# A change to a kernel

A Trainium2 kernel in Tile. Each change is traced through the code before it is run; then its result is given, and at the end why.

## The inputs

From the reference program:

~~~python
D_MODEL = 1024
BATCH = 1
SEQ = 512
DEPTH = 1
GRID_W = 64
CTX_LEN = 256
N_MIX_GROUPS = 4
D_GROUP = D_MODEL // N_MIX_GROUPS
D_MIX = N_MIX_GROUPS * D_GROUP
A_HEADS = 4
A_QK = 32
A_V = D_GROUP // A_HEADS
Q_BLOCK = 128
ROPE_BASE = 10000.0
B_HEADS = 4
B_DIM = D_GROUP // B_HEADS
WIN_R = 8
WIN_C = 16
POOL_SIZES = (2, 4, 8, 16)
POOL_CH = D_GROUP // len(POOL_SIZES)
HY_CH = D_GROUP
HY_ORDER = 2
HY_SHORT = 3
HY_BANDS = 16
HY_EMB = 1 + 2 * HY_BANDS
HY_HIDDEN = 64
HY_SIN_FREQ = 1.0
HY_MIN_DECAY = math.log(1e-2) / 1.5
HY_MAX_DECAY = math.log(1e-2) / 0.3
D_IN = 2 * A_HEADS * 2 * A_QK + A_HEADS * A_V + 3 * B_HEADS * B_DIM + D_GROUP + (HY_ORDER + 1) * HY_CH
N_EXPERTS = 16
N_EXPERT_GROUPS = 4
TOPK_GROUPS = 1
TOP_K = 2
D_EXPERT = 512
EPS = 1e-6
kernel_name = 'hybrid_diffusion_parallel_heads_moe'
F32 = jnp.float32
_drawn_inputs = setup_inputs
def setup_inputs(seed: int = 0) -> dict:
    key = jax.random.key(seed)
    ks = iter(jax.random.split(key, 40))
    def nrm(shape, s):
        return s * jax.random.normal(next(ks), shape, F32)
    return {
        'x': nrm((BATCH, SEQ, D_MODEL), 1.0),
        'c': nrm((BATCH, D_MODEL), 1.0),
        'ctx': nrm((BATCH, CTX_LEN, D_MODEL), 1.0),
        'c_ctx': nrm((D_MODEL,), 1.0),
        'norm1_g': 1.0 + nrm((DEPTH, D_MODEL), 0.1),
        'norm2_g': 1.0 + nrm((DEPTH, D_MODEL), 0.1),
        'ada_w': nrm((DEPTH, D_MODEL, 6 * D_MODEL), 0.5 * D_MODEL ** -0.5),
        'ada_b': nrm((DEPTH, 6 * D_MODEL), 0.02),
        'w_in': nrm((DEPTH, D_MODEL, D_IN), D_MODEL ** -0.5),
        'w_out': nrm((DEPTH, D_MIX, D_MODEL), D_MIX ** -0.5),
        'a_lambda': nrm((DEPTH, 4, A_QK), 0.1),
        'a_subln_g': 1.0 + nrm((DEPTH, A_V), 0.1),
        'b_rpb': nrm((DEPTH, B_HEADS, 2 * WIN_R - 1, 2 * WIN_C - 1), 0.1),
        'pool_w': nrm((DEPTH, len(POOL_SIZES), POOL_CH, POOL_CH), POOL_CH ** -0.5),
        'pool_scale': 1.0 + nrm((DEPTH, D_GROUP), 0.1),
        'hy_short_w': nrm((DEPTH, HY_SHORT, (HY_ORDER + 1) * HY_CH), 0.5),
        'hy_short_b': nrm((DEPTH, (HY_ORDER + 1) * HY_CH), 0.02),
        'hy_f_w1': nrm((DEPTH, HY_EMB, HY_HIDDEN), HY_EMB ** -0.5),
        'hy_f_b1': nrm((DEPTH, HY_HIDDEN), 0.1),
        'hy_f_w2': nrm((DEPTH, HY_HIDDEN, HY_HIDDEN), HY_HIDDEN ** -0.5),
        'hy_f_b2': nrm((DEPTH, HY_HIDDEN), 0.1),
        'hy_f_w3': nrm((DEPTH, HY_HIDDEN, HY_ORDER * 2 * HY_CH), HY_HIDDEN ** -0.5),
        'hy_f_b3': nrm((DEPTH, HY_ORDER * 2 * HY_CH), 0.1),
        'hy_skip': nrm((DEPTH, HY_ORDER, HY_CH), 0.5),
        'router_w': nrm((D_MODEL, N_EXPERTS), D_MODEL ** -0.5),
        'router_b': nrm((N_EXPERTS,), 0.01),
        'moe_w1': nrm((DEPTH, N_EXPERTS, D_MODEL, D_EXPERT), D_MODEL ** -0.5),
        'moe_w3': nrm((DEPTH, N_EXPERTS, D_MODEL, D_EXPERT), D_MODEL ** -0.5),
        'moe_w2': nrm((DEPTH, N_EXPERTS, D_EXPERT, D_MODEL), D_EXPERT ** -0.5),
        'final_g': 1.0 + nrm((D_MODEL,), 0.1),
    }
def setup_inputs(seed=0):
    import zlib
    import numpy as np
    out = dict(_drawn_inputs(seed))
    spreads = {}
    factors = {'a_lambda': 8.0, 'b_rpb': 32.416, 'a_subln_g': 3.203, 'pool_scale': 3.227}
    for name, (base, spread) in spreads.items():
        noise = np.random.default_rng([zlib.crc32(name.encode()), seed]).standard_normal(out[name].shape)
        drawn = base * np.exp(spread * noise) if base else spread * noise
        out[name] = jnp.asarray(drawn.astype(out[name].dtype))
    for name, factor in factors.items():
        out[name] = (out[name] * factor).astype(out[name].dtype)
    return out
~~~

## The kernel

This version passes the check below. Parts that the changes do not touch are left out, as marked.

~~~python
import math
from contextlib import ExitStack
import concourse.bass as bass
import concourse.tile as tile
from concourse import mybir
from concourse._compat import with_exitstack
F32 = mybir.dt.float32
F32R = mybir.dt.float32r
I32 = mybir.dt.int32
AF = mybir.ActivationFunctionType
ALU = mybir.AluOpType
AX = mybir.AxisListType
PSUM = bass.MemoryType.PSUM
DRAM = bass.MemoryType.DRAM
S = 512
CTX = 256
D = 1024
NE = 16
EPS = 1e-6
ND, ND_LO = 2, 2
NS = NE + ND
NX = 8
NSM = 8
BIG = 1.0e30
TWO_PI_INV = 1.0 / (2.0 * math.pi)
MAGIC = 12582912.0
PI_A = 6.28125
PI_B = 0.0019350051879882812
PI_C = 3.0199159819567e-07
PI_MAX = 3.1415925
C_ID, C_ROT, C_BONE, C_ONES, C_LT = 0, 128, 256, 384, 512
C_IOTA = 640
C_TOK = 768
C_BEF = 772
C_VAL = 788
C_KEY = 796
NC_A = 812
OOB = 1024.0
HALF = 0.49609375
W_WIN = (0, 8, 24, 32)
@with_exitstack
def tile_hybrid_block(ctx, tc, ins, out):
    nc = tc.nc
    V, A, G, T, SY = nc.vector, nc.scalar, nc.gpsimd, nc.tensor, nc.sync
    def open_pool(name, side=None, space=None):
        st = ExitStack()
        kw = {"space": space} if space is not None else {"reuse_waits": "tile"}
        if side is not None:
            kw["side"] = side
        return st.enter_context(tc.tile_pool(name=name, bufs=1, **kw)), st
    def classes(pool, *sizes):
        def get(shape, dt, name, bufs=None):
            n = 4 * math.prod(shape[1:])
            for size, cnt in sizes:
                if n <= size:
                    return pool.tile(shape, dt, tag=f"c{size}", name=name, bufs=cnt)
            raise ValueError(name)
        return get
    def f(ap):
        return ap.bitcast(F32)
    def split(hi, lo, src, eng=None):
        A.copy(hi, src)
        (eng or V).tensor_sub(lo, src, f(hi))
    def mm3(ps, a, b, start, stop):
        T.matmul(ps, a[0], b[0], start=start, stop=False)
        T.matmul(ps, a[0], b[1], start=False, stop=False)
        T.matmul(ps, a[1], b[0], start=False, stop=stop)
    cst, _s = open_pool("cst", "left")
    ctx.enter_context(_s)
    rawp, _s = open_pool("rawp", "left")
    ctx.enter_context(_s)
    wsp, _s = open_pool("wsp", "left")
    ctx.enter_context(_s)
    dr = ctx.enter_context(tc.tile_pool(name="dr", bufs=1, space=DRAM))
    NRAW, NWH = 2, 2
    class Weights:
        def __init__(self, srcs, ahead=2, tags=("raw",)):
            self.srcs, self.ahead, self.tags = srcs, ahead, tags
            self.raw, self.hi, self.n = {}, {}, 0
        def load(self, upto):
            for i in range(len(self.raw), min(upto, len(self.srcs))):
                tag = self.tags[i % len(self.tags)]
                pool = rawp if tag == "raw" else wsp
                t = pool.tile([128, 2048], F32, tag=tag, name="raw", bufs=2)
                SY.dma_start(t, self.srcs[i][0])
                self.raw[i] = t
        def split(self, upto):
            for i in range(len(self.hi), min(upto, len(self.srcs))):
                self.load(i + 1)
                if not self.srcs[i][1]:
                    self.hi[i] = None
                    continue
                hi = wsp.tile([128, 2048], F32R, tag="wh", name="wh", bufs=NWH)
                lo = wsp.tile([128, 2048], F32R, tag="wl", name="wl", bufs=NWH)
                split(hi, lo, self.raw[i], self.srcs[i][1])
                self.hi[i] = [hi, lo]
        def next(self):
            self.n += 1
            return self.get(self.n - 1)
        def get(self, i):
            self.load(i + 1 + self.ahead)
            self.split(i + 1)
            if self.hi[i] is None:
                return self.raw[i]
            return self.hi[i]
    def run(g):
        for _ in g:
            pass
    def weave_n(main, fill):
        for n in main:
            for _ in range(n):
                next(fill, None)
        run(fill)
    def weave_part(main, fill):
        for n in main:
            for _ in range(n):
                next(fill, None)
    def chain(*gs):
        for g in gs:
            yield from g
    ca = cst.tile([128, NC_A], F32, name="ca")
# ... lines 122 to 131 left out
    vec = cst.tile([128, ins["vec"].shape[1]], F32, name="vec")
# ... lines 133 to 138 left out
    cvec = cst.tile([128, 8, 2], F32, name="cvec")
    SY.dma_start(cvec, ins["cc"])
    w1s = cst.tile([33, 64], F32, name="w1s")
    G.dma_start(w1s, ins["hw1"])
    w2s = cst.tile([64, 66], F32, name="w2s")
    G.dma_start(w2s, ins["hw2"])
    epsb = cst.tile([128, 1], F32, name="epsb")
    V.memset(epsb, EPS)
    xd, cd = ins["x"], ins["ctx"]
    kspec = dr.tile([2, 2, 128, 4, 256], F32, name="kspec")
    qd = dr.tile([2, 256, 512], F32, name="qd")
    kd = dr.tile([2, 256, 768], F32, name="kd")
    bqd = dr.tile([128, 2, 512], F32, name="bqd")
    bkd = dr.tile([128, 2, 768], F32, name="bkd")
    bvd = dr.tile([768, 256], F32, name="bvd")
    avd = dr.tile([768, 256], F32, name="avd")
    mixd = dr.tile([4, 128, 2, 2, 512], F32, name="mixd")
    rowd = dr.tile([4, 1024], F32, name="rowd")
    xld = dr.tile([512, 1024], F32, name="xld")
    hld = dr.tile([512, 1024], F32, name="hld")
    psx, psx_s = open_pool("psx", None, PSUM)
    pst, pst_s = open_pool("pst", None, PSUM)
    def xbank(name, shape=(128, 512)):
        return psx.tile(list(shape), F32, tag="x", name=name, bufs=2)
    def jbank(name, shape=(128, 512)):
        return psx.tile(list(shape), F32, tag="j", name=name, bufs=2)
    def tbank(name, shape=(128, 512)):
        return pst.tile(list(shape), F32, tag="t", name=name, bufs=2)
# ... lines 167 to 169 left out
    hT = [[htp.tile([128, 4, 512], F32R, name=f"ht{q}{i}") for i in range(2)] for q in range(2)]
    hC = [htp.tile([128, 8, 256], F32R, name=f"hc{q}") for q in range(2)]
    dftp, dftp_s = open_pool("dftp", "left")
    t1, t1_s = open_pool("t1", "right")
    def rstd_of(dst, ssq, n):
        A.activation(dst, ssq, AF.Sqrt, scale=1.0 / n, bias=epsb)
        V.reciprocal(dst, dst)
    def load_x(src, nt):
        xs = []
        for j in range(nt):
            t = t1.tile([128, 1024], F32, tag="xin", name="xin", bufs=6)
            SY.dma_start(t, src[j * 128:(j + 1) * 128, :])
            xs.append(t)
        return xs
    def norm_x(xs):
        nt = len(xs)
        rs = t1.tile([128, nt], F32, name=f"rs{nt}")
        for j in range(nt):
            s1 = t1.tile([128, 1024], F32, tag="xsq", name="xsq", bufs=1)
            A.activation(s1, xs[j], AF.Square, accum_out=rs[:, j:j + 1])
        rstd_of(rs, rs, 1024.0)
        for j in range(nt):
            V.tensor_scalar_mul(xs[j], xs[j], rs[:, j:j + 1])
    fp, fp_s = open_pool("fp", "left")
    fw = classes(fp, (1024, 1), (2048, 6), (4096, 7), (8192, 1))
    zt = fw([33, 512], F32, "zt")
    SY.dma_start(zt, ins["zt"])
# ... lines 197 to 205 left out
    dftf = [[dftp.tile([128, 2, 4, 128], F32R, name=f"fwd{ft}{q}") for q in range(2)] for ft in range(2)]
    def sine(dst, p, bias):
        u = fw([64, 512], F32, "su")
        k = fw([64, 512], F32, "sk")
        V.tensor_scalar(u, p, bias, None, op0=ALU.add)
        V.tensor_scalar(k, u, TWO_PI_INV, MAGIC, op0=ALU.mult, op1=ALU.add)
        V.tensor_scalar(k, k, MAGIC, None, op0=ALU.subtract)
        V.scalar_tensor_tensor(u, k, -PI_A, u, op0=ALU.mult, op1=ALU.add)
        V.scalar_tensor_tensor(u, k, -PI_B, u, op0=ALU.mult, op1=ALU.add)
        V.scalar_tensor_tensor(u, k, -PI_C, u, op0=ALU.mult, op1=ALU.add)
        V.tensor_scalar(u, u, PI_MAX, -PI_MAX, op0=ALU.min, op1=ALU.max)
        A.activation(dst, u, AF.Sin)
# ... lines 218 to 225 left out
        T.matmul(p, w2s[:, 0:64], h1, start=True, stop=True)
        h2 = fw([65, 512], F32, "h2")
        V.memset(h2[64:65, :], 1.0)
        sine(h2[0:64, :], p, w2s[:, 65:66])
        yield 1
        for n in range(2):
            hh = fw([128, 4, 2, 256], F32, "hh")
            sqs = fw([128, 2, 256], F32, "sqs")
            for j in range(4):
                p = xbank("f3")
                T.matmul(p, h2[:, j * 128:(j + 1) * 128], w3s[:, n * 512:(n + 1) * 512], start=True, stop=True)
                V.tensor_tensor(hh[:, j], p.rearrange("p (a c) -> p a c", a=2),
                                dec[:, j, None, :].to_broadcast([128, 2, 256]), op=ALU.mult)
                sq = fw([128, 2, 256], F32, "sq") if j else sqs
                A.activation(sq, hh[:, j], AF.Square)
                if j:
                    V.tensor_add(sqs, sqs, sq)
                if n == 0 and j in (1, 2):
                    for q in range(2):
                        G.dma_start(dftf[j - 1][q], ins["dftf"][:, j - 1, q])
                yield j % 2
            V.memset(hh[0:1, 0, 1, :], 0.0)
            hsp = {nm: [fw([128, 4, 256], F32R, f"h{nm}{q}") for q in range(2)] for nm in "sd"}
            for nm, op in (("s", ALU.add), ("d", ALU.subtract)):
                t = fw([128, 4, 256], F32, "hsd")
                (G if nm == "s" else V).tensor_tensor(t, hh[:, :, 0, :], hh[:, :, 1, :], op=op)
                split(hsp[nm][0], hsp[nm][1], t)
            yield 1
            ss = xbank("ss", (128, 256))
            for dd in range(2):
                T.matmul(ss, ones, sqs[:, dd, :], start=(dd == 0), stop=(dd == 1))
            rn = fw([128, 256], F32, "rn")
            A.activation(rn, ss, AF.Sqrt, bias=epsb)
            V.reciprocal(rn, rn)
            V.tensor_scalar_mul(rn, rn, 1.0 / 512.0)
            for ft in range(2):
                fwd = dftf[ft]
                pk = []
                for m in range(4):
                    p = xbank("fk", (128, 256))
                    for st in range(2):
                        j = (m % 2) * 2 + st
                        mm3(p, [w[:, st, m, :] for w in fwd], [w[:, j] for w in hsp["s" if m < 2 else "d"]],
                            st == 0, st == 1)
                    if m % 2 == 0:
                        t2 = fw([128, 2, 256], F32, "fk")
                        pk.append(t2)
                    V.tensor_tensor(t2[:, m % 2], p, rn, op=ALU.mult)
                    if m == 0:
                        V.scalar_tensor_tensor(t2[:, 0], skp[:, n], 1.0 / 512.0, t2[:, 0], op0=ALU.mult, op1=ALU.add)
                    yield m % 2
                k = fw([128, 4, 256], F32, "kt")
                G.tensor_add(k[:, 0, :], pk[0][:, 0], pk[0][:, 1])
                G.tensor_add(k[:, 1, :], pk[1][:, 0], pk[1][:, 1])
                G.tensor_sub(k[:, 2, :], pk[0][:, 0], pk[0][:, 1])
                G.tensor_sub(k[:, 3, :], pk[1][:, 1], pk[1][:, 0])
                G.dma_start(kspec[n, ft], k)
    sl = cst.tile([128, 8, 2], F32, name="sl")
    A.activation(sl, cvec, AF.Silu)
    pm = pst.tile([128, 32], F32, name="pm")
    md = cst.tile([128, 16, 2], F32, name="md")
    m1 = cst.tile([128, 8, 2], F32, name="m1")
    def ada1():
        for c in range(8):
            t = W1.next().rearrange("p (k n) -> p k n", k=8)
            p = jbank("ad", (2, 256))
            for k in range(8):
                T.matmul(p, sl[:, k, :], t[:, k, :], start=(k == 0), stop=(k == 7))
            r = t1.tile([2, 256], F32, tag="adr", name="adr", bufs=1)
            A.copy(r, p)
            for m in range(2):
                mt = c * 2 + m
                T.transpose(pm[:, mt * 2:mt * 2 + 2], r[:, m * 128:(m + 1) * 128], ident[0:2, 0:2])
            yield
        V.tensor_tensor(md, pm.rearrange("p (a b) -> p a b", b=2), adab[:, :, None].to_broadcast([128, 16, 2]),
                        op=ALU.add)
        V.tensor_scalar_add(m1, md[:, 8:16, :], 1.0)
        V.tensor_tensor(m1, m1, n1g[:, :, None].to_broadcast([128, 8, 2]), op=ALU.mult)
    def modulate(xs, vi):
        nt = len(xs)
        n = nt * 128
        for k in range(8):
            p = tbank("xt")
            for j in range(nt):
                T.transpose(p[:, j * 128:(j + 1) * 128], xs[j][:, k * 128:(k + 1) * 128], ident)
            hf = t1.tile([128, 512], F32, tag="hf", name="hf", bufs=2)
            if vi == 0:
                hi, lo = hT[0][k // 4][:, k % 4, :], hT[1][k // 4][:, k % 4, :]
            else:
                hi, lo = hC[0][:, k, :], hC[1][:, k, :]
            A.activation(hi, p[:, :n], AF.Identity, scale=m1[:, k, vi:vi + 1], bias=md[:, k, vi:vi + 1])
            V.tensor_scalar(hf[:, :n], p[:, :n], m1[:, k, vi:vi + 1], md[:, k, vi:vi + 1], op0=ALU.mult, op1=ALU.add)
            (G if k % 2 else V).tensor_sub(lo, hf[:, :n], f(hi))
            yield
    norm_x(xs_l)
    weave_n(filters(), ada1())
    xs_c = load_x(cd, 2)
    W1.load(9)
    norm_x(xs_c)
    run(modulate(xs_l, 0))
    W1.split(9)
    run(modulate(xs_c, 1))
    fp_s.close()
    t1_s.close()
    pst_s.close()
    pss, pss_s = open_pool("pss", None, PSUM)
    def sbank(name, shape=(128, 512)):
        return pss.tile(list(shape), F32, tag="t", name=name, bufs=4)
    def ada_acc(get, i):
        acc = get([128, 1024], F32, "acc")
        G.memset(acc, 0.0)
        SY.dma_start(acc[0:1, :], ins["adab2"][i:i + 1, :])
        return acc
    def ada_step(t, acc, c):
        for k in range(2):
            V.scalar_tensor_tensor(acc, t[:, k * 1024:(k + 1) * 1024], sl[:, c * 2 + k, 0:1], acc, op0=ALU.mult,
                                   op1=ALU.add)
    mcol = cst.tile([128, 2, 8], F32, name="mcol")
    def ada_fin(i, acc):
        for q in range(2):
            p = jbank("mr", (1, 512))
            T.matmul(p, ones[:, 0:1], acc[:, q * 512:(q + 1) * 512], start=True, stop=True)
            V.tensor_copy(acc[0:1, q * 512:(q + 1) * 512], p)
        A.dma_start(rowd[i:i + 1, :], acc[0:1, :])
        if i in (1, 2):
            p = jbank("rcol", (128, 8))
            for k in range(8):
                T.transpose(p[:, k:k + 1], acc[0:1, k * 128:(k + 1) * 128], ident[0:1, 0:1])
            V.tensor_copy(mcol[:, i - 1], p)
    GS = (7, 8, 1, 0, 2, 4, 6, 3, 5)
    ADA_AT = {8: (0, 0), 1: (0, 2), 0: (1, 0), 2: (1, 2), 4: (2, 0), 6: (2, 2), 3: (3, 0), 5: (3, 2)}
    srcs, at = [(ins["w_in"][GS[0]], G)], {GS[0]: 0}
    for g, nx in zip(GS, GS[1:] + (None,)):
        if nx is not None:
            at[nx] = len(srcs)
            srcs.append((ins["w_in"][nx], G))
        if g in ADA_AT:
            i, c0 = ADA_AT[g]
            at["a", i, c0] = len(srcs)
            srcs += [(ins["ada2"][i, c], None) for c in range(c0, c0 + 2)]
    at["wo"] = len(srcs)
    srcs += [(ins["w_out"][half * 2 + kh], G) for kh in (1, 0) for half in range(2)]
    W2 = Weights(srcs)
    acc_of = {}
    def mid(g, get):
        k = GS.index(g) + 1
        if k < len(GS):
            W2.split(at[GS[k]] + 1)
        if g in ADA_AT:
            i, c0 = ADA_AT[g]
            if c0 == 0:
                acc_of[i] = ada_acc(get, i)
            for c in range(2):
                ada_step(W2.get(at["a", i, c0] + c), acc_of[i], c0 + c)
            if c0 == 2:
                ada_fin(i, acc_of[i])
    def proj_w(g):
        w = W1.next() if g == 9 else W2.get(at[g])
        return [t.rearrange("p (k n) -> p k n", k=8) for t in w]
    def proj_T(g, with_ctx, use, get=None):
        w = proj_w(g)
        for m in range(2):
            pl = jbank("pl")
            for k in range(8):
                mm3(pl, [t[:, k, m * 128:(m + 1) * 128] for t in w], [hT[q][k // 4][:, k % 4, :] for q in range(2)],
                    k == 0, k == 7)
                if k % 2 == 1:
                    yield
            pc = None
            if with_ctx:
                pc = jbank("pc", (128, 256))
                for k in range(8):
                    mm3(pc, [t[:, k, m * 128:(m + 1) * 128] for t in w], [hC[q][:, k, :] for q in range(2)],
                        k == 0, k == 7)
                    if k % 4 == 3:
                        yield
            if m == 0:
                if g == 9:
                    W2.split(1)
                else:
                    mid(g, get)
            use(m, pl, pc)
    def proj_N(g, use, get):
        w = proj_w(g)
        for j in range(6):
            p = jbank("pn", (128, 256))
            for k in range(8):
                a = ([hT[q][k // 4][:, k % 4, j * 128:(j + 1) * 128] for q in range(2)] if j < 4 else
                     [hC[q][:, k, (j - 4) * 128:(j - 3) * 128] for q in range(2)])
                mm3(p, a, [t[:, k, :] for t in w], k == 0, k == 7)
                if k % 4 == 3:
                    yield
            if j == 2:
                mid(g, get)
            use(j, p)
    def put_mix(get, kt_, src):
        t = get([128, 2, 512], F32R, "mx")
        split(t[:, 0], t[:, 1], src)
        SY.dma_start(mixd[kt_ // 2, :, :, kt_ % 2, :], f(t[:]))
    hp_, hp_s = open_pool("hp", "left")
    hw = classes(hp_, (2048, 4), (4096, 3), (8192, 3))
    x1T = hp_.tile([128, 4, 256], F32, name="x1T")
    x2c = hp_.tile([128, 2, 512], F32, name="x2c")
    dfti = [[hp_.tile([128, 2, 2, 256], F32R, name=f"inv{par}{q}") for q in range(2)] for par in range(2)]
    pw_, pw_s = open_pool("pw", "right")
    pw = classes(pw_, (2048, 3), (4096, 2), (6144, 1))
    vt = hw([128, 2, 4, 256], F32R, "vt")
    def short_conv(u, g, m, pl):
        hb = pw([128, 512], F32, "hb")
        A.copy(hb.rearrange("p (r c) -> p c r", r=8), pl.rearrange("p (c r) -> p c r", r=8))
        ct = g * 2 + m
        A.activation(u, hb, AF.Identity, scale=shw[:, 6 + ct:7 + ct], bias=shb[:, ct:ct + 1])
        V.scalar_tensor_tensor(u[:, 1:512], hb[:, 0:511], shw[:, ct:ct + 1], u[:, 1:512], op0=ALU.mult, op1=ALU.add)
        V.scalar_tensor_tensor(u[:, 0:511], hb[:, 1:512], shw[:, 12 + ct:13 + ct], u[:, 0:511], op0=ALU.mult,
                               op1=ALU.add)
    def tr_time(u):
        p = sbank("ut")
        uu = u.rearrange("p (s q) -> p s q", q=2)
        for j in range(4):
            T.transpose(p[:, j * 128:(j + 1) * 128], uu[:, (j % 2) * 128:(j % 2) * 128 + 128, j // 2], ident)
        return p.rearrange("p (j c) -> p j c", j=4)
    def use_v(m, pl, pc):
        u = pw([128, 512], F32, "hu")
        short_conv(u, 2, m, pl)
        p = tr_time(u)
        split(vt[:, 0, :, m * 128:(m + 1) * 128], vt[:, 1, :, m * 128:(m + 1) * 128], p)
    def use_x1(m, pl, pc):
        u = pw([128, 512], F32, "hu")
        short_conv(u, 0, m, pl)
        p = tr_time(u)
        A.copy(x1T[:, :, m * 128:(m + 1) * 128], p)
    def use_x2(m, pl, pc):
        short_conv(x2c[:, m, :], 1, m, pl)
    W2.load(1)
    run(proj_T(9, False, use_v))
    for par in range(2):
        for q in range(2):
            G.dma_start(dfti[par][q], ins["dfti"][:, par, q])
    def spectra(n, src, ys, n0, n1):
        for ft in range(2):
            fwd = dftf[ft]
            K = hw([128, 4, 256], F32, "kt")
            SY.dma_start(K, kspec[n, ft])
            bank = xbank if ft == 0 else sbank
            pe, po = bank("pe"), bank("po")
            for par, pp in ((0, pe), (1, po)):
                for cs in range(2):
                    for st in range(2):
                        mm3(pp[:, cs * 256:(cs + 1) * 256],
                            [w[:, st, cs * 2 + par, :] for w in fwd],
                            [src[:, q, par * 2 + st, :] for q in range(2)], st == 0, st == 1)
            es = hw([128, 512], F32, "es")
            A.copy(es, pe)
            uu = hw([128, 512], F32, "uu")
            vv = hw([128, 512], F32, "vv")
            V.tensor_add(uu, es, po)
            V.tensor_sub(vv, es, po)
            yield n0 if ft == 0 else n1 // 2
            a, c, b, d = (K[:, i, :] for i in range(4))
            yr = hw([128, 4, 256], F32, "yr")
            t = hw([128, 4, 256], F32, "yt")
            V.tensor_mul(yr[:, 0], uu[:, :256], a)
            G.tensor_mul(t[:, 0], uu[:, 256:], c)
            V.tensor_mul(yr[:, 1], uu[:, :256], c)
            G.tensor_mul(t[:, 1], uu[:, 256:], a)
            V.tensor_mul(yr[:, 2], vv[:, :256], b)
            G.tensor_mul(t[:, 2], vv[:, 256:], d)
            V.tensor_mul(yr[:, 3], vv[:, :256], d)
            V.tensor_mul(t[:, 3], vv[:, 256:], b)
            V.tensor_sub(yr[:, 0], yr[:, 0], t[:, 0])
            V.tensor_add(yr[:, 1:3], yr[:, 1:3], t[:, 1:3])
            V.tensor_sub(yr[:, 3], yr[:, 3], t[:, 3])
            V.tensor_add(t[:, 0], yr[:, 0], yr[:, 2])
            G.tensor_sub(t[:, 1], yr[:, 1], yr[:, 3])
            V.tensor_sub(t[:, 2], yr[:, 0], yr[:, 2])
            G.tensor_add(t[:, 3], yr[:, 1], yr[:, 3])
            y = hw([128, 2, 4, 256], F32R, "ysp")
            split(y[:, 0], y[:, 1], t)
            ys.append(y)
            if ft == 1:
                yield n1 - n1 // 2
    def hyconv():
        ys = []
        yield from spectra(0, vt, ys, 4, 8)
        zt2 = hw([128, 2, 4, 256], F32R, "zt2")
        for par in range(2):
            p = xbank("pz")
            gi = dfti[par]
            for st in range(2):
                for ft in range(2):
                    for cs in range(2):
                        mm3(p[:, st * 256:(st + 1) * 256],
                            [gi[q][:, ft, cs, st * 128:(st + 1) * 128] for q in range(2)],
                            [ys[ft][:, q, par * 2 + cs, :] for q in range(2)],
                            ft == 0 and cs == 0, ft == 1 and cs == 1)
            z = hw([128, 2, 256], F32, "zz")
            V.tensor_mul(z, p.rearrange("p (s c) -> p s c", s=2), x1T[:, par * 2:par * 2 + 2, :])
            split(zt2[:, 0, par * 2:par * 2 + 2, :], zt2[:, 1, par * 2:par * 2 + 2, :], z)
            yield 1 if par == 0 else 4
        ys = []
        yield from spectra(1, zt2, ys, 4, 8)
        for m in range(2):
            p = xbank("py")
            for par in range(2):
                for ft in range(2):
                    for cs in range(2):
                        mm3(p[:, par * 256:(par + 1) * 256],
                            [ys[ft][:, q, par * 2 + cs, m * 128:(m + 1) * 128] for q in range(2)],
                            [dfti[par][q][:, ft, cs, :] for q in range(2)],
                            ft == 0 and cs == 0, ft == 1 and cs == 1)
            o = hw([128, 512], F32, "mo")
            for par in range(2):
                V.tensor_tensor(o.rearrange("p (c q r) -> p q r c", q=2, r=8)[:, par],
                                p[:, par * 256:(par + 1) * 256].rearrange("p (r c) -> p r c", r=8),
                                x2c[:, m, :].rearrange("p (r c q) -> p q r c", r=8, q=2)[:, par], op=ALU.mult)
            put_mix(hw, 6 + m, o)
            yield 2
    lp = cst.tile([128, 2, 32], F32, name="lp")
    lr = cst.tile([128, 4], F32, name="lr")
    lv4 = lamv.rearrange("p (a b c) -> p a b c", a=2, b=2)
    V.tensor_mul(lp, lv4[:, :, 0, :], lv4[:, :, 1, :])
    V.tensor_reduce(lr[:, 0:2], lp, axis=AX.X, op=ALU.add)
    A.activation(lr[:, 0:2], lr[:, 0:2], AF.Exp)
    V.tensor_sub(lr[:, 2:3], lr[:, 1:2], lr[:, 0:1])
    V.tensor_scalar_add(lr[:, 3:4], lr[:, 2:3], -0.2)
    nlam = lr[:, 3:4]
    def use_aqk(dst, rope, scale=1.0):
        def use(m, pl, pc):
            q = pw([128, 512], F32, "aq")
            A.activation(q, pl, AF.Copy, scale=scale)
            p = sbank("rp")
            T.matmul(p, rotp, q, start=True, stop=True)
            t = pw([128, 512], F32, "at")
            V.tensor_mul(t, p, rope[:, 1, :])
            G.tensor_mul(q, q, rope[:, 0, :])
            V.tensor_add(q, q, t)
            qs = pw([128, 2, 768], F32R, "aqs")
            split(qs[:, 0, :512], qs[:, 1, :512], q)
            n = 512
            if pc is not None:
                split(qs[:, 0, 512:], qs[:, 1, 512:], pc)
                n = 768
            for i in range(2):
                SY.dma_start(dst[i, m * 128:(m + 1) * 128, :], f(qs[:, i, :n]))
        return use
    def put_v(dst, get):
        def use(j, p):
            t = get([128, 256], F32, "bvs")
            (A.copy if j % 2 else V.tensor_copy)(t, p)
            SY.dma_start(dst[j * 128:(j + 1) * 128, :], t)
        return use
    def projA():
        rope = pw([128, 2, 512], F32, "rope")
        G.dma_start(rope, ins["rope"])
        yield from proj_T(7, False, use_x1, pw)
        yield from proj_T(8, False, use_x2, pw)
        yield from proj_T(1, True, use_aqk(kd, rope), pw)
        yield from proj_T(0, False, use_aqk(qd, rope, -(32 ** -0.5)), pw)
        yield from proj_N(2, put_v(avd, pw), pw)
    weave_n(hyconv(), projA())
    hp_s.close()
    dftp_s.close()
    pw_s.close()
    pss_s.close()
    pss, pss_s = open_pool("pss3", None, PSUM)
    NRB, NR2 = 2, 2
    rb_, rb_s = open_pool("rb", "left")
    ap_, ap_s = open_pool("ap", "left")
    aw = classes(ap_, (2048, 2), (4096, 2), (6144, 6))
    pw_, pw_s = open_pool("pc", "right")
    pw = classes(pw_, (2048, 3), (2112, 3), (4096, 4), (6144, 1))
    def attnA():
        avs = aw([128, 6, 256], F32, "av")
        SY.dma_start(avs, avd.rearrange("(j p) c -> p j c", p=128))
        tiles = [(h, qt) for h in range(4) for qt in range(4)]
        qk, ss, st = {}, {}, {}
        def load(h):
            qs = aw([96, 2, 512], F32R, "qst")
            ks = aw([96, 2, 768], F32R, "kst")
            for cmp in range(2):
                r0 = h * 64 + cmp * 32
                for i, (qi, ki) in enumerate(((0, 0), (1, 0), (0, 1))):
                    SY.dma_start(f(qs[i * 32:(i + 1) * 32, cmp, :]), qd[qi, r0:r0 + 32, :])
                    SY.dma_start(f(ks[i * 32:(i + 1) * 32, cmp, :]), kd[ki, r0:r0 + 32, :])
            qk[h] = (qs, ks)
        def scores(h, qt, cmp):
            qs, ks = qk[h]
            s = pss.tile([128, 1024], F32, tag="s", name="s", bufs=2)
            q = qs[:, cmp, qt * 128:(qt + 1) * 128]
            T.matmul(s[:, 0:512], q, ks[:, cmp, 0:512], start=True, stop=True)
            T.matmul(s[:, 512:768], q, ks[:, cmp, 512:768], start=True, stop=True)
            ss[h, qt, cmp] = s
        def av(h, qp, aT):
            po = xbank("poA", (128, 256))
            for c in range(6):
                T.matmul(po, avs[:, c, (h // 2) * 128:(h // 2 + 1) * 128], aT[:, c, :], start=(c == 0), stop=(c == 5))
            rr = slice((h % 2) * 64, (h % 2) * 64 + 64)
            A.copy(st["os"][rr, qp * 256:(qp + 1) * 256], po[rr, :])
        load(0)
        scores(0, 0, 0)
        scores(0, 0, 1)
        for ti, (h, qt) in enumerate(tiles):
            if qt == 0 and h + 1 < 4:
                load(h + 1)
            if qt == 0 and h % 2 == 0:
                st["os"] = aw([128, 512], F32, "oA")
            ml = cst.tile([128, 4], F32, tag="ml", name="ml", bufs=6)
# ... lines 633 to 680 left out
    def spill_b(m, shape, name, dst):
        if m == 0:
            near[name] = rb_.tile(shape, F32R, tag="rb", name=name + "0", bufs=NRB)
            return near[name], lambda: None
        t = pw(shape, F32R, name)
        return t, lambda: A.dma_start(dst, f(t[:]))
    def use_bk(m, pl, pc):
        t, put = spill_b(m, [128, 2, 768], "bk", bkd)
        split(t[:, 0, :512], t[:, 1, :512], pl)
        split(t[:, 0, 512:], t[:, 1, 512:], pc)
        put()
    def use_bq(m, pl, pc):
        q = pw([128, 512], F32, "bq")
        A.activation(q, pl, AF.Copy, scale=-0.125)
        t, put = spill_b(m, [128, 2, 512], "bq", bqd)
        split(t[:, 0], t[:, 1], q)
        put()
    icn = pw_.tile([128, 2, 512], F32, name="icn")
    G.dma_start(icn, ins["icnt"])
    pwt = cst.tile([128, 2, 128], F32, name="pwt")
    G.dma_start(pwt, ins["poolw"])
    late = []
    def use_pool(m, pl, pc):
        PAD = 8
# ... lines 705 to 723 left out
        def fin():
            p = jbank("pp")
            T.matmul(p, pwt[:, m, :], sm, start=True, stop=True)
            o = pw([128, 512], F32, "po")
            A.activation(o.rearrange("p (c r) -> p r c", r=8), p.rearrange("p (r c) -> p r c", r=8), AF.Copy,
                         scale=psc[:, m:m + 1])
            put_mix(pw, 4 + m, o)
# ... lines 731 to 735 left out
    def projB():
        yield from proj_T(4, True, use_bk, pw)
        yield from proj_T(6, False, use_pool, pw)
        for i, _ in enumerate(proj_T(3, False, use_bq, pw)):
            if i in (2, 3):
                late.pop(0)()
            yield
        yield from proj_N(5, put_v(bvd, pw), pw)
        W2.n = at["wo"]
    def attnB():
# ... lines 746 to 749 left out
        bp_, rel["bp"] = open_pool("bp", "right")
        bw = classes(bp_, (2048, 7), (4096, 8), (6144, 1))
        tiles = [(h, qt) for h in range(4) for qt in range(4)]
        ld, sB, st = {}, {}, {}
# ... lines 754 to 767 left out
        def load_bias(h):
            bias = bw([128, 4, 256], F32, "bias")
            SY.dma_start(bias, ins["bias"][h])
            ld["b", h] = bias
        def scores(h, qt):
            bq, bk, _, _ = ld[h // 2]
            rr = slice((h % 2) * 64, (h % 2) * 64 + 64)
            p = jbank("sB")
            w0 = W_WIN[qt] * 8
            for (o0, k0) in ((0, w0), (256, 512)):
                mm3(p[:, o0:o0 + 256], [bq[rr, q, qt * 128:(qt + 1) * 128] for q in range(2)],
                    [bk[rr, q, k0:k0 + 256] for q in range(2)], True, True)
            sB[h, qt] = p
# ... lines 781 to 784 left out
        for ti, (h, qt) in enumerate(tiles):
# ... lines 786 to 795 left out
            ml = cst.tile([128, 4], F32, tag="ml", name="ml", bufs=6)
# ... lines 797 to 832 left out
    def load_mix(pool, g):
        mixt[g] = pool.tile([128, 2, 2, 512], F32R, name=f"mix{g}")
        SY.dma_start(f(mixt[g][:]), mixd[g])
# ... lines 836 to 841 left out
    wd_, wd_s = open_pool("wd", "left")
    ww = classes(wd_, (2048, 3))
    g1b = wd_.tile([128, 1024], F32, name="g1b")
    xl = [wd_.tile([128, 1024], F32, name=f"xl{j}") for j in range(4)]
    rw = wd_.tile([128, 8, 16], F32, name="rw")
    n2b = wd_.tile([128, 1024], F32, name="n2b")
    def wo_unit(w, half, j, kh):
        p = psb.tile([128, 512], F32, tag="w", name="pw", bufs=4)
        for n, k in enumerate((2, 3, 0, 1) if kh == 1 else (0, 1, 2, 3)):
            mt = mixt[kh * 2 + k // 2]
            mm3(p, [mt[:, q, k % 2, j * 128:(j + 1) * 128] for q in range(2)],
                [w[q].rearrange("p (k n) -> p k n", k=4)[:, k, :] for q in range(2)], n == 0, n == 3)
        t = ww([128, 512], F32, "mo")
        V.tensor_mul(t, p, g1b[:, half * 512:(half + 1) * 512])
        xv = xl[j][:, half * 512:(half + 1) * 512]
        (G if kh == 1 else V).tensor_add(xv, xv, t)
# ... lines 858 to 879 left out
    wp_, wp_s = open_pool("wp", "right")
    we = classes(wp_, (512, 3), (2048, 2), (4096, 6))
    def brow(i, name):
        t = we([128, 1024], F32, name)
        SY.dma_start(t, rowd[i].partition_broadcast(128))
        return t
    lg = rt_.tile([128, 4, 16], F32, name="lg")
    rs2 = rt_.tile([128, 4], F32, name="rs2")
# ... lines 888 to 892 left out
    b16 = rt_.tile([128, 16], F32, name="b16")
# ... lines 894 to 896 left out
    rw2 = rt_.tile([128, 8, 16], F32, name="rw2")
# ... lines 898 to 902 left out
    def rlogit(j, half):
        p = xbank("tH")
        for i in range(4):
            k = half * 4 + i
            T.transpose(p[:, i * 128:(i + 1) * 128], xl[j][:, k * 128:(k + 1) * 128], ident)
        ht = we([128, 4, 128], F32, "htr")
        A.copy(ht, p.rearrange("p (c q) -> p c q", q=128))
        if half == 0:
            plT[j] = jbank("plT", (16, 128))
        for i in range(4):
            k = half * 4 + i
            T.matmul(plT[j], rw2[:, k, :], ht[:, i, :], start=(k == 0), stop=(k == 7))
# ... lines 915 to 945 left out
    mo_, mo_s = open_pool("moe", "left")
    mp = classes(mo_, (2048, 6), (4096, 6))
    def small(shape, name, dt=F32):
        return rs_.tile(shape, dt, name=name)
# ... lines 950 to 969 left out
    def ranks(dst, src, n, nm):
        t = small([128, n, 4, 2, 4], "rk" + nm)
        o = src[:, :, None, :].to_broadcast([128, n, 4, 4])
        m = src[:, :, :, None].to_broadcast([128, n, 4, 4])
        V.tensor_tensor(t[:, :, :, 0, :], o, m, op=ALU.is_equal)
        V.tensor_tensor(t[:, :, :, 1, :], o, m, op=ALU.is_gt)
        V.tensor_tensor(t[:, :, :, 0, :], t[:, :, :, 0, :], bef[:, None].to_broadcast([128, n, 4, 4]), op=ALU.mult)
        V.tensor_reduce(dst, t.rearrange("p n m a b -> p (n m) (a b)"), axis=AX.X, op=ALU.add)
# ... lines 978 to 987 left out
    M = small([128, 4, 16], "r_M")
# ... lines 989 to 1036 left out
    def spread(ohp, q_, r_, msk, k4, nt):
        V.tensor_tensor(ohp[:, k4], iota[:, None, :].to_broadcast([128, 4, 128]),
                        r_[:, k4, None].to_broadcast([128, 4, 128]), op=ALU.is_equal)
        V.tensor_tensor(msk[:, k4], iota[:, None, 0:nt].to_broadcast([128, 4, nt]),
                        q_[:, k4, None].to_broadcast([128, 4, nt]), op=ALU.is_equal)
    def lookup(p, ohp, oht, msk, val, k4):
        nt, nv = msk.shape[2], val.shape[2]
        V.tensor_tensor(oht[:, k4], msk[:, k4, None, :].to_broadcast([128, 4, nv, nt]),
                        val[:, k4, :, None].to_broadcast([128, 4, nv, nt]), op=ALU.mult)
        for i in range(k4.start, k4.stop):
            T.matmul(fl(p), ohp[:, i, :], oht[:, i].rearrange("p a b -> p (a b)"), start=(i == 0), stop=(i == 7))
# ... lines 1048 to 1050 left out
    ohp = mo_.tile([128, 8, 128], F32R, name="ohp")
    oht = [mo_.tile([128, 8, i + 1, NS], F32R, name=f"oht{i}") for i in range(2)]
    msk = mo_.tile([128, 8, NS], F32, name="msk")
# ... lines 1054 to 1060 left out
    xgs = [mo_.tile([128, 1024], F32, name=f"xg{i}") for i in range(2)]
# ... lines 1062 to 1064 left out
    def gather(xg, tix, rows=128):
        G.indirect_dma_start(out=xg[0:rows], out_offset=None, in_=hld[:, :],
                             in_offset=bass.IndirectOffsetOnAxis(ap=tab["ids"][0:rows, 0, tix:tix + 1], axis=0),
                             bounds_check=511, oob_is_err=False)
# ... lines 1069 to 1115 left out
    NRC = 3
    rings = [(rb_, "rb", NRB), (rawp, "raw", NRAW), (r2_, "r2", NR2), (rc_, "rc", NRC)]
    rot = [0]
    def ring_tile(name):
        tot = sum(n for _, _, n in rings)
        i = rot[0] % tot
        rot[0] += 1
        for pool, tag, n in rings:
            if i < n:
                return pool.tile([128, 2048], F32, tag=tag, name=name, bufs=n)
            i -= n
    mw = ins["moe_w"]
    mwr = mw.rearrange("e c p n -> (e c p) n")
    g2b = mo_.tile([128, 1024], F32, name="g2b")
    SY.dma_start(g2b, rowd[3].partition_broadcast(128))
    def x_prep(xg, get, small=False):
# ... lines 1132 to 1136 left out
        for g in range(2):
            p = psm.tile([128, 4, r], F32, tag="tp", name="tpx", bufs=2)
# ... lines 1139 to 1149 left out
    def mm(st, ps, x, k, w, start, stop):
        if st["small"]:
            T.matmul(ps, x[:, k, :], w[0], start=start, stop=False)
            T.matmul(ps, x[:, k, :], w[1], start=False, stop=stop)
        else:
            mm3(ps, [t[:, k, :] for t in x], w, start, stop)
    def up(st, c, w):
        if c == 0:
            st["ph"] = psm.tile([128, 2, 512], F32, tag="h", name="h", bufs=2)
        wv = [t_.rearrange("p (k n) -> p k n", k=4) for t_ in w]
        for i in range(4):
            k = (c // 2) * 4 + i
            mm(st, st["ph"][:, c % 2, :], st["xT"], k, [v[:, i, :] for v in wv], k == 0, k == 7)
# ... lines 1163 to 1175 left out
    def act_t(st, get):
        r = 64 if st["small"] else 128
        p = psm.tile([128, 4, r], F32, tag="tp", name="tph", bufs=2)
        for i in range(4):
            T.transpose(p[:, i, :], st["hs"][:, i * 128:(i + 1) * 128], ident[0:r, 0:r])
        if st["small"]:
            hx = get([128, 4, 2, 64], F32R, "hxs")
            split(hx[:, :, 0, :], hx[:, :, 1, :], p)
            st["hx"] = hx.rearrange("p k a b -> p k (a b)")
        else:
            st["hx"] = [get([128, 4, 128], F32R, f"hx{q}") for q in range(2)]
            split(st["hx"][0], st["hx"][1], p)
    def down(st, c, w):
        if c == 4:
            st["py"] = psm.tile([128, 2, 512], F32, tag="y", name="y", bufs=1)
        wv = [t_.rearrange("p (k n) -> p k n", k=2) for t_ in w]
        for i in range(2):
            fk = (c - 4) * 2 + i
            for n in range(2):
                mm(st, st["py"][:, n, :], st["hx"], fk, [v[:, i, n * 512:(n + 1) * 512] for v in wv], fk == 0, fk == 3)
# ... lines 1196 to 1198 left out
        py = st["py"]
# ... lines 1200 to 1212 left out
    NW = 4
    AHEAD = 3
    WC = 1280
    def w_moe(i):
        i %= NW
        pool, x, n = (wsp, "", NWH) if i < 2 else (rc_, "2", NW - 2)
        return [pool.tile([128, 2048], F32R, tag=q + x, name=q, bufs=n) for q in ("wh", "wl")]
    order = [0, 1, 8, 9, 2, 10, 3, 11, 4, 12, 5, 13, 6, 14, 7, 15]
    tiles = []
# ... lines 1222 to 1225 left out
    of = lambda s: [t for t, x in enumerate(tiles) if x[0] == s]
# ... lines 1227 to 1243 left out
    def load_w(t, s, c):
        if s < 2:
            SY.dma_start(t, mw[s, c])
            return
        if s not in eids:
            eids[s] = SY.value_load(eosi[0:1, s:s + 1], min_val=0, max_val=NE - 1)
        SY.dma_start(t, mw[bass.ds(eids[s], 1), c].rearrange("e p n -> p (e n)"))
    def ensure(m):
        n = len(wq)
        while n <= m:
            s, c = chunks[n]
            t = ring_tile("mw")
            load_w(t, s, c)
            w = w_moe(n)
            A.copy(w[0], t)
            for eng, cs_ in ((V, slice(0, WC)), (G, slice(WC, 2048))):
                eng.tensor_sub(w[1][:, cs_], t[:, cs_], f(w[0][:, cs_]))
            wq[chunks[n]] = w
            n += 1
# ... lines 1263 to 1265 left out
    def prep_next():
        k = prepped[0]
        if k < len(tiles):
            sts[k]["xT"] = x_prep(xgs[k % 2], mp, tiles[k][2])
            if k + 2 < len(tiles):
                gather(xgs[k % 2], tiles[k + 2][3], rows_of(k + 2))
            prepped[0] += 1
# ... lines 1273 to 1297 left out
    fg = fi_.tile([128, 1024], F32, name="fgb")
    SY.dma_start(fg, ins["fg"].partition_broadcast(128))
    nxv = nc.values_load(nxi[0:1, 0:1], min_val=0, max_val=NX)
    with tc.If(nxv > 0):
        ov_, ov_s = open_pool("over", "left")
        ow = lambda shape, dt, name: ov_.tile(shape, dt, tag=name, name=name, bufs=1)
# ... lines 1304 to 1323 left out
        for nm, val in (("i", vid), ("g", vg)):
            o_ = ow([128, 8, val.shape[2], NX], F32R, "ox" + nm)
            p = psm.tile([128, val.shape[2], NX], F32, tag="tp", name="px" + nm, bufs=2)
# ... lines 1327 to 1356 left out
    wrm = cst.tile([128, 1], F32, name="wrm")
    A.activation(wrm, epsb, AF.Sqrt)
    xvs = []
    for j in range(4):
        xvs.append(fi_.tile([128, 1024], F32, name=f"xvf{j}"))
        SY.dma_start(xvs[j], xld[j * 128:(j + 1) * 128, :])
    for j in range(4):
        xv = xvs[j]
        r = cst.tile([128, 1], F32, tag="xr", name="xr", bufs=4)
        o = fi_.tile([128, 1024], F32, tag="o", name="o", bufs=4)
# ... lines 1367 to 1440 left out
def _layout(inp):
# ... lines 1442 to 1456 left out
    vec[:, 50] = np.tile(g["a_subln_g"][0], 2)
# ... lines 1458 to 1473 left out
    pw = np.zeros((128, 2, 128), f32)
# ... lines 1475 to 1501 left out
def kernel(**inputs):
# ... lines 1503 to 1510 left out
    for name, a in data.items():
        arrays[f"in_{name}_dram"] = a
        aps[name] = nc.dram_tensor(f"in_{name}_dram", a.shape, _mybir.dt.from_np(a.dtype), kind="ExternalInput").ap()
    o = nc.dram_tensor("out_0_dram", (S, D), _mybir.dt.from_np(_np.dtype("float32")), kind="ExternalOutput").ap()
# ... lines 1515 to 1520 left out
~~~

## The check

Each version is built for the chip and then run in the instruction-level simulator with its race detector on. The run must end, and the outputs must be finite and agree with the reference within bounds. A version can fail by a data race, a semaphore race, a deadlock, NaN or inf, wrong values, a read of memory that it has not written, or a refusal by the build. The simulator fills memory that was never written with NaN and refuses most reads of bytes that still belong to an earlier tile. Tile gives a tile its slot at its first write; tiles of one tag take their slots in the order in which the code first writes them, while other ready work may be reordered; a deadlock over slots is found when the kernel is built.

## Change 1, to the kernel above

~~~diff
--- before.py
+++ after.py
@@ -423,12 +423,12 @@
         split(t[:, 0], t[:, 1], src)
         SY.dma_start(mixd[kt_ // 2, :, :, kt_ % 2, :], f(t[:]))
     hp_, hp_s = open_pool("hp", "left")
-    hw = classes(hp_, (2048, 4), (4096, 3), (8192, 3))
+    hw = classes(hp_, (2048, 3), (4096, 3), (8192, 3))
     x1T = hp_.tile([128, 4, 256], F32, name="x1T")
     x2c = hp_.tile([128, 2, 512], F32, name="x2c")
     dfti = [[hp_.tile([128, 2, 2, 256], F32R, name=f"inv{par}{q}") for q in range(2)] for par in range(2)]
     pw_, pw_s = open_pool("pw", "right")
-    pw = classes(pw_, (2048, 3), (4096, 2), (6144, 1))
+    pw = classes(pw_, (2048, 4), (4096, 2), (6144, 1))
     vt = hw([128, 2, 4, 256], F32R, "vt")
     def short_conv(u, g, m, pl):
         hb = pw([128, 512], F32, "hb")
~~~

### Trace

1. The diff has two hunks in effect.
   - `hw = classes(hp_, (2048, 4), ...)` becomes `(2048, 3)`: tag `c2048` of pool `hp` (left side) loses one slot of 2048 bytes per partition.
   - `pw = classes(pw_, (2048, 3), ...)` becomes `(2048, 4)`: tag `c2048` of the first `pw` pool (right side) gains one slot of 2048 bytes. No shape, index, PSUM bank or explicit semaphore is touched.

2. Space. Left loses 2048 bytes, right gains 2048 bytes. Both pools are open during `weave_n(hyconv(), projA())` and both close straight after it, so the sum while both are open is unchanged. `hp` opens before `pw`; between them nothing else is opened. The right side holds only `pw` here, since `t1_s.close()` ran earlier. Two stacks growing toward each other meet only through the sum, which is equal. This closes on 2048 - 2048 = 0.

3. Users of `hw` c2048: a tile of at most 2048 bytes and, by `get`, the first size that fits.
   - `spectra`: `es`, `uu`, `vv`, each [128,512] fp32, 2048 bytes.
   - `hyconv`: `z` [128,2,256], 2048 bytes; `o` [128,512], 2048 bytes.
   - `put_mix(hw, 6 + m, o)`: `t` is [128,2,512], 4096 bytes, so c4096.
   The c4096 class holds `kt`, `yr`, `yt` and `mx`; c8192 holds `vt`, `ysp`, `zt2`. Those counts are unchanged.

4. Question: does any stretch need four live c2048 tiles? In one `spectra` trip, `es` is first written by `A.copy(es, pe)`, `uu` by `V.tensor_add(uu, es, po)`, `vv` by `V.tensor_sub(vv, es, po)`. All three are live together at the `sub`: exactly three slots. First writes run es0, uu0, vv0, es1, uu1, vv1, then z0, z1, then es2 and so on.

5. First trips with three slots. es0 takes slot 0, uu0 slot 1, vv0 slot 2. es1 (trip ft=1) needs slot 0, freed once `V.tensor_sub(vv, es, po)` of ft=0 has read it; that needs only `pe`, `po` and vv0's slot. uu1 needs slot 1, freed after `G.tensor_mul(t[:, 1], uu[:, 256:], a)` and its neighbours. These need `K`, `yr`, `t` of ft=0. vv1 needs vv0's last read, `V.tensor_mul(t[:, 3], vv[:, 256:], b)`. All of these come earlier in the code than the new write, so no cycle forms within this tag.

6. Is there a crossing with another tag? c4096 has three slots: kt0, yr0, yt0, then kt1, yr1, yt1. kt1 (the `SY.dma_start(K, kspec[n, ft])`) waits for kt0's last read, `V.tensor_mul(yr[:, 3], vv[:, :256], d)` or the G product with `d`, whichever ends last. Those wait on uu0/vv0, already allocated. In ft=1, `es` is written before `yr`, and its wait is on ft=0 reads only. Every wait runs from later code to earlier code.

7. Middle trip: z0 takes the slot of es1, z1 that of uu1, with `split` of z0 the last reader. es2 comes after vv1's reads. es of n=1 depends on `zt2`, made from z; z is read by `split(zt2[...], ..., z)` before es2 in code. Last trip: after es3, uu3, vv3, the two `o` tiles of `put_mix` take freed slots; each is read only by `split`, and c4096 `mx` then waits for kt3/yr3 readers. These close in code order.

8. PSUM: with fewer slots, `es` may hold `pe` longer, delaying `xbank` reuse (two slots) and `sbank` use by `projA`. Could `projA` then wait on `hyconv` in a ring? `projA`'s `rp` tiles can wait for `po` of ft=1, released by `V.tensor_sub(vv, es, po)`, whose slot needs only earlier reads. No later-code instruction is required.

9. `pw` c2048: `hb`, `hu`, `aq`, `at`, `bvs`. `rope` is 4096, `acc` 4096, `aqs` 6144. Live peak in `use_aqk`: `aq`, `at`, two tiles; `use_v`: `hu`, `hb`, two. A fourth slot only widens the rotation. `use_v` runs before the weave, when `W2.split(1)` uses other tags.

10. Data races: slot reuse is ordered by the tile releases; a `pw` `bvs` tile read by `SY.dma_start` must complete before reuse. `reuse_waits="tile"` is passed to both pools as before, and every reader in these classes is a printed tile access. No raw address is formed on them. The queue of DMA on SY may wait on slots (`kt` loads), but earlier SY entries depend on earlier code only.

11. The hidden lines (`attnA`, `attnB`, `use_pool` and others) use later pools of the same name, opened anew after `pw_s.close()`, so they do not bear on these counts.

12. Weighing: the riskiest place is `vv` in `spectra`, which now uses the third and last slot while `es` and `uu` are live; three are enough, as step 4 counts, and the space sum is even. Forecast: the version builds, runs to the end, and gives the same values.

Verdict before the run: it passes the check (chance of passing: 93 in 100).

### Result

The version passed the check.

## Why change 1 passed

A near version deadlocked:

~~~text
DeadlockException: Deadlock detected!
Tile yt_885 (needed by I-887, InstTensorTensor from kernel.py::488) is waiting for a slot of tag 'c4096' of pool 'hp' (bufs=2); all of that tag's slots are held by kt_819, yr_884.
Tile pl_1408 (needed by I-1409, InstMatmult from kernel.py::65) is waiting for a slot of tag 'j' of pool 'psx' (bufs=2); all of that tag's slots are held by pc_1368, pl_1323.
Tile wh_1646 (needed by I-1648, InstTensorCopy from kernel.py::62) is waiting for a slot of tag 'wh' (without tag= or offset=, a tile's tag is its name) of pool 'wsp' (bufs=2); all of that tag's slots are held by wh_1287, wh_1497.
[cut]
~~~

From that version to this one:

~~~diff
--- before.py
+++ after.py
@@ -424,5 +424,5 @@
         SY.dma_start(mixd[kt_ // 2, :, :, kt_ % 2, :], f(t[:]))
     hp_, hp_s = open_pool("hp", "left")
-    hw = classes(hp_, (2048, 5), (4096, 2), (8192, 3))
+    hw = classes(hp_, (2048, 3), (4096, 3), (8192, 3))
     x1T = hp_.tile([128, 4, 256], F32, name="x1T")
     x2c = hp_.tile([128, 2, 512], F32, name="x2c")
~~~

The tight spot is the new count of three in `hw = classes(hp_, (2048, 3), (4096, 3), (8192, 3))`. In `spectra`, `es`, `uu` and `vv` are all live at `V.tensor_sub(vv, es, po)`: three tiles for three slots. The next trip's `es` waits only for reads written earlier in the code, and `z` and `o` take freed slots in turn. The `pw` tag merely gains a slot.

The same line's second pair is equally tight. `kt`, `yr` and `yt` overlap: `V.tensor_mul(yr[:, 0], uu[:, :256], a)` reads `K`, `G.tensor_mul(t[:, 0], uu[:, 256:], c)` writes `t` while `yr` is live, and `K` is read until `V.tensor_mul(t[:, 3], vv[:, 256:], b)`. The near version gave that tag two slots, and the message says `yt_885` waits while `kt_819, yr_884` hold both. `kt` cannot be freed before the last product is written into `t`, nor `yr` before it is combined with `t`. The waits of `pl_1408` and `wh_1646` are likely knock-on effects.

The first two classes of both lines sum to 18432 bytes per partition (5·2048 + 2·4096 and 3·2048 + 3·4096), so the near version traded a needed slot for spare ones. The rule comes from the message and the code: a tag needs as many slots as tiles live together.

On a chip. No chip run of this version is shown, and a pass in the simulator leaves that open.

The trace in hindsight. The forecast was right. Step 4 decided it: three live tiles for three slots; step 2's equal space sum holds. Step 2's "The right side holds only `pw` here" is not shown by the code: the pool of `hT` and `hC`, which `projA` still reads, is opened in left-out lines and its side is not printed. The equal sum does not need that claim.

Step 6 is false on "kt0's last read, `V.tensor_mul(yr[:, 3], vv[:, :256], d)` or the G product with `d`": `V.tensor_mul(t[:, 3], vv[:, 256:], b)` also reads `K` and comes after both in the code. Its conclusion stands. That step listed the `c4096` slots but did not say that all three are live together, which the near run shows.

Step 11 is false on "later pools of the same name": only the variable `pw` is reused, for a pool named "pc", while `attnA` draws on "ap" and `attnB` on "bp". It also leans on left-out lines of `attnA` and `use_pool`.

The result settles the doubts of steps 6 to 8 about waits closing in a ring.

To carry over. When slots are moved between size classes of a pool, count for each class the tiles live at once in the tightest loop body, including operands still to be read, and check that the class keeps at least that many slots.
